# A change to a kernel

A Trainium2 kernel in Tile. Each change is traced through the code before it is run; then its result is given, and at the end why.

## The inputs

From the reference program:

~~~python
D_MODEL = 1024
BATCH = 1
SEQ = 1024
DEPTH = 1
DEC_BATCH = 8
DEC_SEQ = 1
PAST_LEN = 8192
PAGE_SIZE = 128
LRU_WIDTH = D_MODEL
LRU_BLOCKS = 16
LRU_BLOCK = LRU_WIDTH // LRU_BLOCKS
CONV_W = 4
LRU_C = 8.0
N_HEADS = 16
N_KV = 4
HEAD_DIM = D_MODEL // N_HEADS
GROUP = N_HEADS // N_KV
WINDOW = 128
Q_W = N_HEADS * HEAD_DIM
KV_W = N_KV * HEAD_DIM
N_MEM = 256
N_XHEADS = 4
XHEAD_DIM = D_MODEL // N_XHEADS
XW = N_XHEADS * XHEAD_DIM
N_BRANCH = 3
D_FF = -(-8 * D_MODEL // (3 * 256)) * 256
LN_EPS = 1e-5
ALPHA = (2 * DEPTH) ** 0.25
BETA = (8 * DEPTH) ** -0.25
COL_WIDTHS = (LRU_WIDTH, LRU_WIDTH, Q_W, KV_W, KV_W, XW, N_BRANCH * D_MODEL)
SPLIT_IDX = [int(c) for c in np.cumsum(COL_WIDTHS)[:-1]]
IN_COLS = int(sum(COL_WIDTHS))
kernel_name = "hybrid_rglru_swa_memxattn_decode_step"
_drawn_inputs = setup_inputs
def setup_inputs(seed: int = 0) -> dict:
    key = jax.random.key(seed)
    ks = iter(jax.random.split(key, 40))
    nrm = lambda shape, s=1.0: jax.random.normal(next(ks), shape, jnp.float32) * s
    L = DEPTH
    a_init = jax.random.uniform(next(ks), (L, LRU_WIDTH), jnp.float32, 0.9, 0.999)
    return {
        "x_prompt": nrm((BATCH, SEQ, D_MODEL)),
        "x_sample": nrm((DEC_BATCH, DEC_SEQ, D_MODEL)),
        "state_conv": nrm((L, DEC_BATCH, CONV_W - 1, LRU_WIDTH)),
        "state_h": nrm((L, DEC_BATCH, LRU_WIDTH)),
        "cache_win_k": nrm((L, DEC_BATCH, WINDOW, N_KV, HEAD_DIM)),
        "cache_win_v": nrm((L, DEC_BATCH, WINDOW, N_KV, HEAD_DIM)),
        "cache_mem_k": nrm((L, DEC_BATCH, N_MEM, N_XHEADS, XHEAD_DIM)),
        "cache_mem_v": nrm((L, DEC_BATCH, N_MEM, N_XHEADS, XHEAD_DIM)),
        "mem_prompt": nrm((BATCH, N_MEM, D_MODEL)),
        "w_mem_kv": nrm((L, D_MODEL, 2 * XW), D_MODEL ** -0.5),
        "w_in": nrm((L, D_MODEL, IN_COLS), D_MODEL ** -0.5),
        "b_gates": nrm((L, N_BRANCH, D_MODEL), 0.02),
        "conv_w": nrm((L, CONV_W, LRU_WIDTH), CONV_W ** -0.5),
        "conv_b": nrm((L, LRU_WIDTH), 0.02),
        "lru_wa": nrm((L, LRU_BLOCKS, LRU_BLOCK, LRU_BLOCK), LRU_BLOCK ** -0.5),
        "lru_ba": nrm((L, LRU_WIDTH), 0.02),
        "lru_wx": nrm((L, LRU_BLOCKS, LRU_BLOCK, LRU_BLOCK), LRU_BLOCK ** -0.5),
        "lru_bx": nrm((L, LRU_WIDTH), 0.02),
        "lru_lambda": jnp.log(a_init) - jnp.log1p(-a_init),
        "sinks": nrm((L, N_HEADS), 0.5),
        "w_branch": nrm((L, N_BRANCH, D_MODEL, D_MODEL), D_MODEL ** -0.5),
        "w_out": nrm((L, D_MODEL, D_MODEL), BETA * D_MODEL ** -0.5),
        "ln1_g": 1.0 + nrm((L, D_MODEL), 0.02),
        "ln1_b": nrm((L, D_MODEL), 0.02),
        "w_gate_up": nrm((L, D_MODEL, 2 * D_FF), D_MODEL ** -0.5),
        "w_down": nrm((L, D_FF, D_MODEL), BETA * D_FF ** -0.5),
        "ln2_g": 1.0 + nrm((L, D_MODEL), 0.02),
        "ln2_b": nrm((L, D_MODEL), 0.02),
    }
def setup_inputs(seed=0):
    import zlib
    import numpy as np
    out = dict(_drawn_inputs(seed))
    spreads = {}
    factors = {'b_gates': 37.608,
     'lru_ba': 8.0,
     'lru_bx': 7.369,
     'sinks': 30.685,
     'ln1_g': 2.716,
     'ln1_b': 2.797,
     'ln2_g': 7.88,
     'ln2_b': 8.752}
    for name, (base, spread) in spreads.items():
        noise = np.random.default_rng([zlib.crc32(name.encode()), seed]).standard_normal(out[name].shape)
        drawn = base * np.exp(spread * noise) if base else spread * noise
        out[name] = __import__('jax').numpy.asarray(drawn.astype(out[name].dtype))
    for name, factor in factors.items():
        out[name] = (out[name] * factor).astype(out[name].dtype)
    return out
~~~

## The kernel

This version passes the check below. Parts that the changes do not touch are left out, as marked.

~~~python
import math
from collections import deque
from contextlib import ExitStack
from functools import partial
from itertools import accumulate, chain
import concourse.bass as bass
import concourse.tile as tile
from concourse import mybir
F32 = mybir.dt.float32
F32R = mybir.dt.float32r
AF = mybir.ActivationFunctionType
ALU = mybir.AluOpType
# ... lines 13 to 29 left out
NA = 384
# ... lines 31 to 67 left out
V_BG, V_CW, V_CB, V_BA, V_BX, V_LAM = 0, 24, 56, 64, 72, 80
V_G1, V_B1, V_G2, V_B2, V_SNK, V_SNKD, V_EPS, V_N = 88, 96, 104, 112, 120, 136, 137, 138
class Builder:
# ... lines 71 to 73 left out
        self.io = io
# ... lines 75 to 88 left out
    def split_scaled(self, hi, lo, src, scale):
        nc = self.nc
        nc.scalar.mul(hi, src, scale)
        nc.vector.scalar_tensor_tensor(lo, src, scale, hi.bitcast(F32), op0=ALU.mult, op1=ALU.subtract)
# ... lines 93 to 122 left out
    def branch_rows(self, br, c):
        act = self.act.setdefault(br, [[None] * 3 for _ in range(KT)])
        t0, n = CH[c]
        for k in range(KT):
# ... lines 127 to 130 left out
            queue = self.nc.gpsimd if br != "c" and c < 2 else self.nc.sync
            queue.dma_start(lo.bitcast(F32), self.scr[br][:, k, t0:t0 + n])
# ... lines 133 to 152 left out
    def setup(self):
        nc, ctx, tc, io = self.nc, self.ctx, self.tc, self.io
        self.cst = ctx.enter_context(tc.tile_pool(name="cst", bufs=1))
# ... lines 156 to 159 left out
        self.vec = self.cst.tile([P, V_N], F32, name="vec")
        nc.vector.memset(self.ones.bitcast(F32), 1.0 / D)
        self.shift = self.cst.tile([P, P], F32R, name="shift")
        nc.vector.memset(self.shift.bitcast(F32), -1.0 / 256)
        idle = self.bank("o", "idle")[:, :P]
        for _ in range(WARM):
            nc.tensor.matmul(idle, self.ones, self.ones, start=True, stop=True)
    def load_consts(self):
        nc, io = self.nc, self.io
        nc.sync.dma_start(self.ident, io["cst"][:, 0:P])
    def zt(self, name):
        return self.z.tile([P, T], F32, tag="z", name=name, bufs=9)
    def opening(self):
        nc, io, tc = self.nc, self.io, self.tc
        for j in range(4 * len(T_ROOMS)):
            self.tp.tile([P, 4, QS], F32R, tag=f"t{j}", name=f"troom{j}", bufs=1)
        self.ts = [[None] * 7, [None] * 7]
        self.xraw, self.xt, x = {}, {}, {}
        w = {}
        def weight(u, m):
            src = io["win"][36 + 2 * u + m]
            held = u and self.t_room(4, m, f"w{u}{m}")
            for e in range(2):
                n = 512 - (u + m + e == 0) * 384
                raw = self.half_raw(src[:, e * 512:e * 512 + n], n, f"wo{u}{m}{e}")
                if u:
                    hi, lo = (a.rearrange("p k n -> p (k n)")[:, e * 512:(e + 1) * 512] for a in held)
                else:
                    hi, lo = self.half_pair(f"wo{u}{m}{e}_")
                self.split(hi[:, :n], lo[:, :n], raw[:, :n])
                if n < 512:
                    yield
                    nc.sync.dma_start(raw[:, n:], src[:, n:512])
                    self.split(hi[:, n:], lo[:, n:], raw[:, n:])
                yield [(hi[:, i:i + P], lo[:, i:i + P]) for i in range(0, 512, P)]
        def piece(q, kh, parts=(4,)):
            th, p = q // 2, q % 2
            raw = self.zt(f"x{kh}{q}")
            src = io["xQ"][kh, q]
            i = {(0, 0): 0, (1, 0): 3, (1, 1): 5}.get((kh, th))
            hi, lo = self.t_room(6 if i is None else i, p, f"t{kh}{q}")
            self.xraw[kh, th, p] = raw
            x[kh, q] = hi, lo
            if i is not None:
                self.ts[p][i] = hi, lo
            for n, k in zip(parts, accumulate(parts, initial=0)):
                cut = slice(k * QN, (k + n) * QN)
                self.x_loaded = nc.sync.dma_start(raw[:, cut], src[:, cut]).ins
                self.split(hi[:, k:k + n, :QN], lo[:, k:k + n, :QN], raw[:, cut].rearrange("p (k n) -> p k n", n=QN))
                yield
        def bank(q, u, m):
            return self.bank(("mm", "s", "t")[(2 * u + m) % 3], f"uo{u}{m}_{q}")[:, :QN]
        def rows(q, kh):
            return [tuple(a[:, k, :QN] for a in x[kh, q]) for k in range(4)]
        def gated(q, u, m, ps):
            t = self.w1.tile([P, QN], F32, tag=("p1s", "p5s")[m], name=f"uot{u}{m}_{q}", bufs=2)
            g = 2 * u + m
            nc.scalar.activation(t, ps, AF.Tanh, bias=self.hbg[:, g:g + 1], scale=0.5)
            nc.sync.dma_start(self.scr["g"][:, g, q * QN:(q + 1) * QN], t)
        def products(q, u):
            for m in range(2):
                ps = bank(q, u, m)
                self.mm3(ps, list(zip(w[u, m], rows(q, 0) + rows(q, 1))))
                gated(q, u, m, ps)
        def half(ps, kh, ws):
            for k, ((sh, sl), (xh, xl)) in enumerate(zip(ws, rows(0, kh))):
                mm = partial(nc.tensor.matmul, ps, skip_group_check=kh > 0)
                mm(sh, xh, start=kh + k == 0, stop=False)
                mm(sh, xl, start=False, stop=False)
                mm(sl, xh, start=False, stop=k == 3)
        tiles = [(u, m) for u in OPENING for m in range(2)]
        self.hbg = self.cst.tile([P, 24], F32, name="hbg")
        made = {t: weight(*t) for t in tiles}
        ps, firsts = {}, {}
        for kh in range(2):
            for n, t in enumerate(tiles):
                xs = piece(0, kh, (1, 1, 2) if kh == 0 else (2, 2)) if n == 0 else ()
                if n + kh == 0:
                    next(made[t])
                    next(xs)
                ws = next(made[t])
# ... lines 241 to 249 stand in the diff
                    gated(0, *t, ps[t])
                else:
                    firsts[t] = ws
        for q in PIECES[1:]:
            for kh in range(2):
                list(piece(q, kh))
        with tc.issue_after(self.x_loaded):
            self.load_consts()
            self.load_lru()
        for u in OPENING:
            products(PIECES[1], u)
        for p in range(2):
            self.x_sums(p)
            for u in OPENING:
                products(PIECES[2 + p], u)
    def t_room(self, i, p, name):
        at = 4 * T_ROOMS.index(i) + 2 * p
        return [self.tp.tile([P, 4, QS], F32R, tag=f"t{at + e}", name=f"{name}{x}", bufs=1) for e, x in enumerate("hl")]
    def x_keep(self, i, p, src, sign=1.0):
        hi, lo = self.t_room(i, p, f"ts{i}{p}")
        self.ts[p][i] = hi, lo
        src = src.rearrange("p (k n) -> p k n", k=4)
        split = self.split if sign > 0 else partial(self.split_scaled, scale=sign)
        split(hi[:, :, :QN], lo[:, :, :QN], src)
    def x_sums(self, p):
        nc = self.nc
        x = lambda kh, th: self.xraw[kh, th, p]
        def both(name, a, b, op=ALU.subtract):
            self.xt[name, p] = self.zt(f"{name}_{p}")
            nc.vector.tensor_tensor(self.xt[name, p], a, b, op)
            return self.xt[name, p]
        self.x_keep(1, p, both("t1", x(0, 0), x(0, 1)))
        t3 = both("t3", x(1, 1), x(0, 1))
        t2 = both("t2", t3, x(0, 0), ALU.add)
        self.x_keep(2, p, t2, -1.0)
        both("t4", t2, x(1, 0))
    def fast_load(self, u, src0, src1):
        h = D // 2
        st = {"raw": [[None, None], [None, None]], "u": u}
        def load(*halves):
            for j, e in halves:
                src = (src0, src1)[j]
                st["raw"][j][e] = self.half_raw(src[:, e * h:(e + 1) * h], h, f"ur{u}_{j}{e}")
        st["load"] = load
        return st
    def fast_quarter(self, st, i):
        nc, ((a11, a12), (a21, a22)), u = self.nc, st["raw"], st["u"]
        if i in (1, 2, 4, 5):
            src = self.ws.tile([P, D // 2], F32, tag="sum", name=f"us{u}_{i}", bufs=self.sums)
            a, b = {1: (a21, a22), 2: (st.get(1), a11), 4: (a11, a21), 5: (st.get(2), a12)}[i]
            nc.vector.tensor_add(src, a, b)
            st[i] = src
        else:
            src = {0: a11, 3: a12, 6: a22}[i]
        hi, lo = self.half_pair(f"u{u}_{i}")
        self.split(hi, lo, src)
        st["q", i] = hi, lo
    def fast_product(self, st, i, p, ts, ps, opens):
        nc = self.nc
        sh, sl = st["q", i]
        th, tl = ts[p][i]
        mm = partial(nc.tensor.matmul, ps, skip_group_check=not opens)
        for k in range(4):
            w, xh, xl = slice(k * P, (k + 1) * P), th[:, k, :QN], tl[:, k, :QN]
            mm(sh[:, w], xh, start=opens and k == 0, stop=False)
            mm(sh[:, w], xl, start=False, stop=False)
            self.last_mm = mm(sl[:, w], xh, start=False, stop=k == 3).ins
    def fast_step(self, st, i, ts, finish):
        nc, u = self.nc, st["u"]
        cols = lambda th, p: slice(HT * th + QN * p, HT * th + QN * (p + 1))
        small = lambda tag, p: self.w1.tile([P, QN], F32, tag=tag, name=f"{tag}{u}_{p}", bufs=2)
        if i == 3:
            st["za"] = self.zt(f"za{u}")
        if i == 4:
            st["zb"] = self.zt(f"zb{u}")
        for p in range(2):
            if i == 0:
                st["b", p] = self.bank("mm", f"ub{u}_{p}")[:, :QN]
            elif i == 1:
                st["d", p] = self.bank("t", f"ud{u}_{p}")[:, :QN]
            elif i == 3:
# ... lines 331 to 337 left out
            elif i == 3:
                self.last_vec = nc.vector.tensor_add(st["za"][:, cols(0, p)], c, st["s", 0, p]).ins
            elif i == 4:
                self.last_vec = nc.vector.scalar_tensor_tensor(st["zb"][:, cols(1, p)], b, -1.0, st["s", 1, p],
                                                               op0=ALU.mult, op1=ALU.subtract).ins
            elif i == 5:
# ... lines 344 to 357 left out
        nc, io, tc = self.nc, self.io, self.tc
# ... lines 359 to 399 left out
    def spill(self, z, m, name, scale):
# ... lines 401 to 403 left out
        nc.scalar.mul(hp.bitcast(F32R), zp, scale)
        nc.vector.scalar_tensor_tensor(zp.bitcast(F32R), zp, scale, hp, op0=ALU.mult, op1=ALU.subtract)
# ... lines 406 to 408 left out
        nc, io = self.nc, self.io
# ... lines 410 to 429 left out
        nc, io = self.nc, self.io
# ... lines 431 to 438 left out
        nc, io = self.nc, self.io
# ... lines 440 to 479 left out
    def mem_scores(self, h, half, q, mk):
        nc = self.nc
        out = []
        for pr in range(2):
# ... lines 484 to 493 left out
            for u in range(2):
                nc.scalar.activation(p[:, u * 256:(u + 1) * 256], s[:, u * 256:(u + 1) * 256], AF.Exp,
                                     bias=st[:, u:u + 1], scale=1.0, accum_out=st[:, 2 + u:3 + u])
# ... lines 497 to 566 left out
    def win_scores(self, kv, ops, b):
# ... lines 568 to 578 left out
        for pr in range(2):
# ... lines 580 to 585 left out
            for u in range(2):
                g = 2 * pr + u
                nc.vector.tensor_tensor_reduce(pg[g], s[:, u * 256:u * 256 + n], msk, 1.0, snk[:, g:g + 1],
                                               ALU.add, ALU.min, st[:, g:g + 1])
        for g in range(4):
            x = p[:, g, :n + 1]
            nc.scalar.activation(x, x, AF.Exp, bias=st[:, g:g + 1], scale=-1.0, accum_out=st[:, 4 + g:5 + g])
# ... lines 593 to 612 left out
    def win_values(self, kv, vs, b, pp):
# ... lines 614 to 623 left out
        for i in range(2):
            dst = self.scr["s"][:, 2 * kv + i, b * P:(b + 1) * P].rearrange("(e d) t -> d e t", e=2)
            nc.sync.dma_start(dst, ob[:, i * 256:(i + 1) * 256].rearrange("p (e t) -> p e t", e=2))
# ... lines 627 to 646 left out
    def product(self, step, br, m, c, wb, gate):
# ... lines 648 to 651 left out
        dst = self.M[m][:, t0:t0 + n]
        if step == 0:
            nc.vector.scalar_tensor_tensor(dst, t, 1.0, ps, op0=ALU.add, op1=ALU.mult)
            return
        self.last_vec = nc.vector.scalar_tensor_tensor(t, t, 1.0, ps, op0=ALU.add, op1=ALU.mult).ins
        nc.vector.tensor_add(dst, dst, t)
        if step == 2:
            hi, lo = self.hl(m, t0, n)
            self.split(hi, lo, dst)
            self.merged[m][c] = (hi, lo)
    def branch(self, step, br):
# ... lines 663 to 666 left out
        for m, c in order:
            if br == "a" and m == 0 and c:
                self.load_branch(br, c)
            elif (br, m, c) in ROWS_AT:
# ... lines 671 to 681 left out
    def lru_consts(self):
        nc = self.nc
        lam = self.vec[:, V_LAM:V_LAM + KT]
# ... lines 685 to 689 left out
        nc.vector.tensor_scalar_mul(self.nsnk, self.vec[:, V_SNK:V_SNK + 16], -1.0)
        nc.vector.tensor_scalar_mul(self.hba, self.vec[:, V_BA:V_BA + 8], 0.5)
        nc.vector.tensor_scalar_mul(self.hbx, self.vec[:, V_BX:V_BX + 8], 0.5)
        nc.vector.scalar_tensor_tensor(t, lam, -1.0, lam, op0=ALU.mult, op1=ALU.max)
        nc.scalar.activation(e, t, AF.Exp, scale=-1.0)
# ... lines 695 to 703 left out
        nc.vector.tensor_scalar(t, lam, -1.0, 0.0, op0=ALU.mult, op1=ALU.max)
        nc.vector.scalar_tensor_tensor(t, acc, 2.0, t, op0=ALU.mult, op1=ALU.add)
# ... lines 706 to 719 left out
        nc, io = self.nc, self.io
# ... lines 721 to 724 left out
    def lru(self, m, xr, yr):
        nc, io, vec = self.nc, self.io, self.vec
        col = lambda base: vec[:, base + m:base + m + 1]
# ... lines 728 to 732 left out
        nc.scalar.activation(xc, xr, AF.Identity, bias=col(V_CB), scale=cw[3])
        buf = self.scv[:, m, :, :]
        for i in (2, 1, 0):
            d = 3 - i
            stt(xc[:, d:TP], xr[:, :TP - d], cw[i], xc[:, d:TP], op0=ALU.mult, op1=ALU.add)
            stt(xc[:, TP:T], buf[:, i, :], cw[i], xc[:, TP:T], op0=ALU.mult, op1=ALU.add)
# ... lines 739 to 745 left out
        for c, (t0, n) in enumerate(THIRDS):
# ... lines 747 to 749 left out
            for j, (dst, hb) in enumerate(((a, self.hba), (ti, self.hbx))):
                ps = self.bank("o", f"g{m}_{j}_{c}")[:, :n]
                self.mm3(ps, [((wgh[:, j * P:(j + 1) * P], wgl[:, j * P:(j + 1) * P]), (xch, xcl))])
                nc.scalar.activation(dst[:, t0:t0 + n], ps, AF.Tanh, bias=hb[:, m:m + 1], scale=0.5)
                yield
        sp2, sp4n = self.sp2[:, m:m + 1], self.sp4n[:, m:m + 1]
        stt(ti, ti, 1.0, xc, op0=ALU.add, op1=ALU.mult)
        th = self.zt(f"th{m}")
        nc.scalar.activation(th, a, AF.Tanh, bias=sp2, scale=sp2)
        yield
        nc.scalar.activation(a, a, AF.Exp, bias=sp4n, scale=sp4n)
# ... lines 761 to 763 left out
        stt(th, a, 1.0, th, op0=ALU.add, op1=ALU.mult)
        yield
        stt(sq, a, 1.0, sq, op0=ALU.add, op1=ALU.mult)
        nc.gpsimd.tensor_scalar(a, th, -1.0, 1.0, op0=ALU.mult, op1=ALU.add)
        yield
        stt(ti, ti, 0.5, sq, op0=ALU.mult, op1=ALU.mult)
        yield
        nc.vector.tensor_tensor_scan(sq[:, :TP], a[:, :TP], ti[:, :TP], 0.0, op0=ALU.mult, op1=ALU.add)
# ... lines 772 to 777 left out
        nc.scalar.activation(g, yr, AF.Square, scale=GELU_A)
        yield
        stt(g, g, 1.0, yr, op0=ALU.add, op1=ALU.mult)
        nc.scalar.activation(g, g, AF.Tanh, scale=GELU_C)
        yield
        stt(g, g, 1.0, yr, op0=ALU.add, op1=ALU.mult)
        yield
        stt(g, sq, 0.5, g, op0=ALU.mult, op1=ALU.mult)
# ... lines 786 to 794 left out
    def dec_mem(self, h):
        nc, io, ph = self.nc, self.io, self.dp
# ... lines 797 to 817 left out
        for b in range(NB):
# ... lines 819 to 821 left out
            for kt in range(2):
                junk = ph.tile([P, 256], F32, tag="dj", name=f"dcj{b}_{h}_{kt}", bufs=1)
                nc.vector.scalar_tensor_tensor(junk, kk[:, kt * 256:(kt + 1) * 256], 1.0,
                                               qb[:, (b % 2) * 256:(b % 2 + 1) * 256], op0=ALU.mult, op1=ALU.mult,
# ... lines 826 to 834 left out
        nc.scalar.activation(pr, ps[:NB, :256], AF.Exp, bias=st[:NB, 0:1], scale=1.0, accum_out=st[:NB, 1:2])
# ... lines 836 to 843 left out
        for b in range(NB):
# ... lines 845 to 847 left out
            for f in range(2):
                junk = ph.tile([P, 256], F32, tag="dj", name=f"dcw{b}_{h}_{f}", bufs=1)
                nc.vector.scalar_tensor_tensor(junk, vv[:, f * 256:(f + 1) * 256], 1.0,
                                               pb[:, (b % 2) * 256:(b % 2 + 1) * 256], op0=ALU.mult, op1=ALU.mult,
# ... lines 852 to 854 left out
    def dec_heads(self, dst, src, to):
        nc = self.nc
        half = lambda r: slice(r * 64, r * 64 + 64)
        for e in range(2):
            for r in range(2):
                for j in range(2):
                    m = 4 * j + 2 * e
                    if to:
                        nc.vector.tensor_copy(dst[half(e), :, j, e, r::2].rearrange("p b i -> p i b"),
                                              src[half(r), m:m + 2, :])
                    else:
                        nc.scalar.copy(dst[half(r), m:m + 2, :], src[half(e), :, j, e, r::2].rearrange("p b i -> p i b"))
    def dec_load(self, what):
        nc, io, kd = self.nc, self.io, self.kd.rearrange("p (m b) -> p m b", b=NB)
# ... lines 869 to 880 left out
        nc, io, dp = self.nc, self.io, self.dp
# ... lines 882 to 901 left out
    def dec_win_softmax(self):
        nc, dp = self.nc, self.dp
        ps = self.bank("mm", "dst")
# ... lines 905 to 907 left out
        snk = self.vec[:, V_SNKD:V_SNKD + 1]
# ... lines 909 to 911 left out
        nc.scalar.activation(pr, ps[:, :P], AF.Exp, bias=st[:, 0:1], scale=1.0, accum_out=st[:, 1:2])
        nc.scalar.activation(st[:, 2:3], snk, AF.Exp, bias=st[:, 0:1], scale=1.0)
# ... lines 914 to 920 left out
        nc, io, dp = self.nc, self.io, self.dp
# ... lines 922 to 960 left out
    def layer_norm(self, c, r, s1, gcol, emit, name, late=False, bank="o"):
# ... lines 962 to 969 left out
            nc.scalar.activation(sq, r[m], AF.Square)
            if m:
                nc.vector.tensor_add(s2, s2, sq)
            if m % 4 == 3:
                yield
        var = self.col_mean(s2, n, f"{name}va{c}", bank)
        rs = ph.tile([P, CW], F32, tag="s2", name=f"{name}rs{c}", bufs=1)[:, :n]
        nc.scalar.activation(rs, var, AF.Sqrt, bias=self.vec[:, V_EPS:V_EPS + 1])
        if late:
            yield
        nc.vector.reciprocal(rs, rs)
        for m in range(KT):
            nc.vector.scalar_tensor_tensor(r[m], r[m], self.vec[:, gcol + m:gcol + m + 1], rs, op0=ALU.mult,
                                           op1=ALU.mult)
            emit(m, r[m])
            if m == 3:
                yield
    def norm_step(self):
        if self.norm is not None:
            with self.tc.issue_after(self.last_mm):
                next(self.norm, None)
    def norm_start(self, norm):
        self.norm = norm
        next(norm)
    def last_layer_norm(self, n, r, product, gcol, emit, view):
        nc, ph = self.nc, self.ph
        ones = self.ones.bitcast(F32)
        tile_ = lambda tag, name, bufs: view(ph.tile([P, n], F32, tag=tag, name=name, bufs=bufs))
        s1, s2 = tile_("s1", "ls1", 1), tile_("s2", "ls2", 1)
        hi, lo = (view(ph.tile([P, n], F32R, tag=f"c0{e}", name=f"c0{e}", bufs=1)) for e in "hl")
        e1, e2 = (view(self.bank("t", x)[:, :n]) for x in ("le1", "le2"))
        def account(m):
            sq = s2 if m == 0 else tile_("sq", f"lsq{m}", 2)
            nc.scalar.activation(sq, r[m], AF.Square)
            if m == 7:
                return sq
            if m == 1:
                nc.vector.tensor_add(s1, r[0], r[1])
            elif m:
                nc.vector.tensor_add(s1, s1, r[m])
            if m:
                nc.gpsimd.tensor_add(s2, s2, sq)
        for m in range(KT):
            ps = view(product(m, m < LATE))
            if m in LAST_AT:
                with self.behind_weights():
                    self.norm_step()
            if m >= LATE:
                nc.tensor.matmul(ps, self.shift, hi, start=False, stop=False)
                nc.tensor.matmul(ps, self.shift, lo, start=False, stop=True)
            nc.vector.scalar_tensor_tensor(r[m], r[m], ALPHA, ps, op0=ALU.mult, op1=ALU.add)
            if m == 1:
                s = tile_("xres", "lc0", 2)
                nc.vector.tensor_add(s, r[0], r[1])
                self.split(hi, lo, s)
            elif m == LATE - 1:
                with self.tc.issue_after(self.last_mm):
                    c0 = view(self.bank("o", "c0")[:, :n])
                    nc.tensor.matmul(c0, self.shift, hi, start=True, stop=False)
                    nc.tensor.matmul(c0, self.shift, lo, start=False, stop=True)
                for k in range(LATE):
                    nc.vector.tensor_add(r[k], c0, r[k])
                    account(k)
            elif m >= LATE:
                sq = account(m)
        nc.tensor.matmul(e1, ones, s1, start=True, stop=False)
        nc.tensor.matmul(e2, ones, s2, start=True, stop=False)
        nc.tensor.matmul(e1, ones, r[7], start=False, stop=True)
        nc.tensor.matmul(e2, ones, sq, start=False, stop=True)
        mu, rs = tile_("xres", "lmu", 2), tile_("gt", "lrs", 1)
        nc.scalar.activation(rs, e1, AF.Square)
        nc.scalar.copy(mu, e1)
        nc.vector.tensor_sub(rs, e2, rs)
        nc.scalar.activation(rs, rs, AF.Sqrt, bias=self.vec[:, V_EPS:V_EPS + 1])
        for m in (0, 3, 4, 5, 6, 7, 2):
            (nc.gpsimd if m else nc.vector).tensor_sub(r[m], r[m], mu)
        last = nc.vector.reciprocal(rs, rs).ins
        self.norm_step()
        for m in (0, 3, 4, 5, 6, 1, 7, 2):
            with self.tc.issue_after(last):
# ... lines 1050 to 1056 stand in the diff
        self.norm = None
        w = [None] * KT
        for c, (t0, n) in enumerate(CH):
            s1 = ph.tile([P, CW], F32, tag="s1", name=f"o1s{c}", bufs=1)[:, :n]
            rs = []
            for m in range(KT):
                if c == 0:
                    w[m] = self.resident(io["wout"][m], KT, f"wo{m}", 0)
                ps = self.mm_res(w[m], merged, c, f"op{m}_{c}", tag=("mm", "s")[m % 2])
                if m in NORM_AT:
                    self.norm_step()
                xr = ph.tile([P, CW], F32, tag="xres", name=f"xres{m}_{c}", bufs=2)[:, :n]
                nc.sync.dma_start(xr, io["xT"][:, m, t0:t0 + n])
                nc.scalar.mul(xr, xr, ALPHA)
                r = self.accs[m][:, t0:t0 + n]
                self.last_vec = nc.vector.scalar_tensor_tensor(r, ps, 0.5, xr, op0=ALU.mult, op1=ALU.add).ins
                if m == 1:
                    nc.vector.tensor_add(s1, rs[0], r)
                elif m > 1:
                    nc.vector.tensor_add(s1, s1, r)
                rs.append(r)
                self.sum_turn(6, 4)
            def emit(m, v, t0=t0, n=n):
                hi, lo = self.hl(m, t0, n)
                nc.scalar.activation(v, v, AF.Identity, bias=self.vec[:, V_B1 + m:V_B1 + m + 1])
                self.split(hi, lo, v)
            self.norm_start(self.layer_norm(c, rs, s1, V_G1, emit, "n1"))
    def direct_units(self):
        nc, io = self.nc, self.io
        def held(src, n, name):
            out = []
            for e in range(2):
                raw = self.half_raw(src[:, e * 512:(e + 1) * 512], 512, f"{name}r{e}_")
                hi, lo = (self.tp.tile([P, HT], F32R, tag="t", name=f"{name}{x}{e}_", bufs=32)[:, :512] for x in "hl")
                self.split(hi, lo, raw)
                out += [(hi[:, i:i + P], lo[:, i:i + P]) for i in range(0, 512, P)]
            return out
        def piece(f, q, wg, wu):
            t0, n = DIRECT_AT[q]
            act = [self.hl(k, t0, n) for k in range(KT)]
            pg, pu = (self.bank(tag, f"f{x}{f}_{q}")[:, :n] for tag, x in ((("s", "t")[q % 2], "g"), ("mm", "u")))
            self.mm3(pg, list(zip(wg, act)))
            for _ in range(2):
                self.norm_step()
            t = self.w1.tile([P, 264], F32, tag="gt", name=f"ft{f}_{q}", bufs=2)[:, :n]
            nc.scalar.activation(t, pg, AF.Tanh, scale=0.5)
            nc.vector.scalar_tensor_tensor(t, t, 1.0, pg, op0=ALU.add, op1=ALU.mult)
            self.mm3(pu, list(zip(wu, act)))
            nc.vector.scalar_tensor_tensor(t, pu, 0.5, t, op0=ALU.mult, op1=ALU.mult)
            nc.sync.dma_start(self.scf[f][:, t0:t0 + n], t)
        w = {}
        for f in DIRECT:
            make = self.weights if f == 0 else held
            w[f] = [make(io["wgu"][x + f], D, f"wf{x}_{f}") for x in (0, NF)]
        self.ht = [[None] * 4 for _ in range(7)]
        for n, m, q in ((0, 0, 0), (3, 4, 0), (5, 4, 1)):
            self.ht[n] = [[self.hl(m + k, (q + 2 * p) * QN, QN) for p in range(2)] for k in range(4)]
        for q in range(4):
            for f in DIRECT:
                piece(f, q, *w[f])
            yield
    def h_sums(self, i):
        nc = self.nc
        def room(i, k):
            return tuple(self.tp.tile([P, HT], F32R, tag="t", name=f"h{i}_{k}{x}", bufs=32) for x in "hl")
        def pair(i, k, src, sign=1.0, own=None):
            hi, lo = own or room(i, k)
            self.ht[i][k] = [(hi[:, o:o + QN], lo[:, o:o + QN]) for o in (0, QN)]
            (self.split if sign > 0 else partial(self.split_scaled, scale=sign))(hi, lo, src)
        wide = lambda name, k: self.cb.tile([P, HT], F32, tag="w", name=f"{name}{k}", bufs=6)
        two = lambda a: a.rearrange("p (q n) -> p q n", q=2)
        x = lambda kh, th, k: self.accs[4 * kh + k].rearrange("p (q h n) -> p q h n", q=2, h=2)[:, :, th, :]
        if i == 2:
            self.t2 = [None] * 4
            own = [[room(i, k) for k in range(4)] for i in (2, 4)]
        for k in range(4):
            if i == 1:
                t1 = wide("t1", k)
                nc.vector.tensor_sub(two(t1), x(0, 0, k), x(0, 1, k))
                pair(1, k, t1)
            elif i == 2:
# ... lines 1138 to 1147 left out
    def unit_step(self, st, i):
        nc, f = self.nc, st["u"]
        small = lambda tag, p: self.w2.tile([P, QN], F32, tag=tag, name=f"{tag}{f}_{p}", bufs=2)
        for p in range(2):
            if i == 0:
                st["b", p] = self.bank("mm", f"fb{f}_{p}")[:, :QN]
            elif i == 1:
                st["d", p] = self.bank("t", f"fd{f}_{p}")[:, :QN]
            elif i == 3:
# ... lines 1157 to 1178 left out
            elif i == 3:
                self.last_vec = nc.vector.tensor_add(za[:, lo_], c, st["s", 0, p]).ins
            elif i == 4:
                st["zb", p] = small("zb", p)
                self.last_vec = nc.vector.scalar_tensor_tensor(st["zb", p], b, -0.5, st["s", 1, p],
                                                               op0=ALU.mult, op1=ALU.subtract).ins
            elif self.held is None:
# ... lines 1186 to 1188 left out
    def unit_end(self, st, i, p, f, za, t, b, d):
        nc, lo_, hi_ = self.nc, slice(0, QN), slice(QN, HT)
        if i == 5:
            nc.vector.tensor_add(za[:, hi_], d, st["s", 2, p])
            nc.scalar.activation(t, za, AF.Tanh, scale=0.5)
            nc.vector.scalar_tensor_tensor(t, t, 1.0, za, op0=ALU.add, op1=ALU.mult)
            nc.vector.tensor_mul(t[:, hi_], t[:, hi_], st["zb", p])
        else:
            self.last_vec = nc.vector.scalar_tensor_tensor(t[:, lo_], b, -0.5, t[:, lo_], op0=ALU.mult, op1=ALU.mult).ins
# ... lines 1198 to 1200 left out
    def sum_turn(self, period, at):
# ... lines 1202 to 1204 left out
        elif n == at and self.sum_job:
# ... lines 1206 to 1228 left out
    def row_sums(self, k, x00, x01, x10, x11, t1, t4, queue):
# ... lines 1230 to 1232 left out
        nc.vector.scalar_tensor_tensor(x00, x01, -1.0, x00, op0=ALU.mult, op1=ALU.subtract)
        nc.vector.scalar_tensor_tensor(t4, x00, -1.0, x10, op0=ALU.mult, op1=ALU.subtract)
        for i, a in ((1, t1), (4, x01), (2, x00), (6, t4)):
            queue.dma_start(self.scs[k][:, ROW_AT[i] * NA:(ROW_AT[i] + 1) * NA], a)
# ... lines 1237 to 1244 left out
        io, st = self.io, {}
# ... lines 1246 to 1283 left out
        yield
    def row_pair(self, side, k, name, src, n):
        hi, lo = (self.gd.tile([P, NA], F32R, tag=f"{side}{2 * k + e}", name=f"g{x}{name}", bufs=1)[:, :n]
                  for e, x in enumerate("hl"))
        dst = lo.bitcast(F32)
        self.nc.gpsimd.dma_start(dst.rearrange("p (q n) -> p q n", q=2) if n != NA else dst, src)
        self.row_cast = self.split(hi, lo, dst)
        return hi, lo
    def down_row(self, i, k, side):
        if i in ROW_AT:
            src = self.scs[k][:, ROW_AT[i] * NA:(ROW_AT[i] + 1) * NA]
        else:
            f, o = {0: (k, 0), 3: (k + KD, 0), 5: (k + KD, HT)}[i]
            src = self.scf[f][:, o:o + NA]
        return self.row_pair(side, k, f"{i}_{k}", src, NA)
    def last_row(self, f):
        src = self.scf[f].rearrange("p (q n) -> p q n", q=2)[:, :, NA:]
        return self.row_pair("ba"[f // KD], f % KD, f"c_{f}", src, 2 * NC)
    def kept(self, i, j, e):
        return self.gd.tile([P, DOWN_PIECES[e][1] * P], F32R, tag=f"k{i}{j}{e}", name=f"wk{i}_{j}_{e}", bufs=1)
    def down_weights(self, i, j, e):
        k0, nk = DOWN_PIECES[e]
        o, n = k0 * P, nk * P
        if i in SUM_AT:
            src = self.scw[j][:, SUM_AT[i], o:o + n]
        else:
            o += (i > 0) * KD * P
            src = self.io["wdn"][2 * j + (i == 6)][:, o:o + n]
        raw = self.half_raw(src, n, f"wd{i}_{j}_{e}r")
        if i in KEPT:
            hi = self.wpool.tile([P, D // 2], F32R, tag="qh", name=f"wd{i}_{j}_{e}h", bufs=5)
            lo = self.lows[i, j, e] = self.kept(i, j, e)
        else:
            hi, lo = self.half_pair(f"wd{i}_{j}_{e}")
        self.cast_w, self.sub_w = self.split(hi[:, :n], lo[:, :n], raw[:, :n]), self.last_sub
        return hi, lo
    def weights_of(self, kind, *at):
        if kind == "l":
            return self.last_weights(*at)
        return self.first_weights.get(at) or self.down_weights(*at)
    def behind_weights(self):
        held = ExitStack()
        held.enter_context(self.tc.issue_after(self.cast_w))
        held.enter_context(self.tc.issue_after(self.sub_w))
        return held
    def last_weights(self, m, kh, e):
        k0, nk = DOWN_PIECES[e]
        o, n = (kh * KD + k0) * P, nk * P
        raw = self.half_raw(self.io["wdn"][m][:, o:o + n], n, f"wl{m}_{kh}_{e}r")
        i = (0, 3, None, 6)[2 * (m % 2) + kh]
        if i is None:
            hi, lo = self.half_pair(f"wl{m}_{kh}_{e}")
            self.cast_w, self.sub_w = self.split(hi[:, :n], lo[:, :n], raw[:, :n]), self.last_sub
        else:
            hi, lo = self.wpool.tile([P, D // 2], F32R, tag="qh", name=f"wl{m}_{kh}_{e}h", bufs=5), self.lows[i, m // 2, e]
            self.cast_w = self.nc.scalar.copy(hi[:, :n], raw[:, :n]).ins
        return hi, lo
    def rooms(self):
        side = lambda x, ks: [(f"{x}{2 * k + e}", NA) for k in ks for e in range(2)]
        low = lambda i, js: [(f"k{i}{j}{e}", DOWN_PIECES[e][1] * P) for j in js for e in range(3)]
        for tag, n in (low(6, range(4)) + low(3, (0,)) + low(0, range(4)) + side("a", range(8, KD)) + low(3, (1, 2, 3))
                       + side("b", range(KD)) + [("pad", 64)] + side("a", range(8))):
            self.gd.tile([P, n], F32R, tag=tag, name=f"room_{tag}", bufs=1)
    def down_begin(self):
        self.norm, self.lows = None, {}
        self.rooms()
        first = partial(self.down_row, DOWN_ORDER[0])
        self.first_rows = [first(k, "a") for k in range(8)]
        self.first_weights = {(DOWN_ORDER[0], 0, e): self.down_weights(DOWN_ORDER[0], 0, e) for e in range(3)}
        with self.tc.issue_after(self.row_cast):
            self.first_weights.update({(DOWN_ORDER[0], 1, e): self.down_weights(DOWN_ORDER[0], 1, e) for e in range(3)})
            for held in self.held:
                held()
        self.first_rows += [first(k, "a") for k in range(8, KD)]
    def down(self):
        nc, io, ph = self.nc, self.io, self.ph
        at = (0, HT)
        r = [[a[:, o:o + NA] for a in self.accs] for o in at]
        act = self.first_rows
        banks = {}
# ... lines 1364 to 1372 stand in the diff
            m += 2 * j
            dst = r[side][m]
            if i in (0, 2):
                nc.vector.scalar_tensor_tensor(dst, dst, ALPHA, ps, op0=ALU.mult, op1=ALU.add)
            elif i in (1, 6):
                nc.vector.scalar_tensor_tensor(dst, dst, ALPHA, ps, op0=ALU.mult, op1=ALU.subtract)
            elif i == 4:
                nc.vector.tensor_sub(dst, dst, ps)
            else:
                nc.vector.tensor_add(dst, dst, ps)
            if i in (3, 4, 5, 6):
                done[side].append(dst)
                if len(done[side]) == 2:
                    nc.vector.tensor_add(s1[side], *done[side])
                elif len(done[side]) > 2:
                    nc.vector.tensor_add(s1[side], s1[side], dst)
        def norm_of(side):
            emit = emit_to(lambda m: io["o_y"][:, m, at[side]:at[side] + NA])
            self.norm_start(self.layer_norm(side, r[side], s1[side], V_G2, emit, "n2", True, "t"))
        halves = [(m, 0) for m in range(EARLY)] + [(m, kh) for m in range(KT) for kh in range(m < EARLY, 2)]
        pieces = [("d", i, j) for i in DOWN_ORDER for j in range(KT // 2)] + [("l", *h) for h in halves]
        pieces = deque((*p, e) for p in pieces for e in range(len(DOWN_PIECES)))
        ready = deque()
        def fetch():
            if pieces:
                ready.append(self.weights_of(*pieces.popleft()))
            return ready
        for _ in range(2):
            fetch()
        last = [None] * NF
        for n, i in enumerate(DOWN_ORDER):
            ahead = deque(range(KD))
            nxt = [None] * KD
            for j in range(KT // 2):
                opens = i in (0, 1, 3)
                if opens:
                    tag = ("mm", "o", "mm", "mm")[j] if i == 0 else "st"[j % 2]
                    banks["b" if i == 0 else "c", j] = self.bank(tag, f"dl{i}_{j}")[:, :NA]
                ps = banks["b" if i in (0, 2, 4, 6) else "c", j]
                mm = partial(nc.tensor.matmul, ps, skip_group_check=not opens)
                for e, (k0, nk) in enumerate(DOWN_PIECES):
                    wh, wl = fetch().popleft()
                    for k in range(k0, k0 + nk):
                        w = slice((k - k0) * P, (k - k0 + 1) * P)
                        xh, xl = act[k]
                        mm(wh[:, w], xh, start=opens and k == 0, stop=False)
                        mm(wh[:, w], xl, start=False, stop=False)
                        self.last_mm = mm(wl[:, w], xh, start=False, stop=k == KD - 1).ins
                    with self.behind_weights():
                        if ahead:
                            k = ahead.popleft()
                            if i == 6:
                                last[k] = self.last_row(k)
                            else:
                                nxt[k] = self.down_row(DOWN_ORDER[n + 1], k, "ba"[n % 2])
                        if i == 6 and (j, e) in ((1, 2), (2, 2)):
                            self.norm_step()
                evict(i, j, ps)
            act = nxt
            if i == 0:
                self.last_sums()
            if i == 4:
                norm_of(1)
        later = deque(range(KD, NF))
        open_ = {}
        def half(m, kh, ps, closes):
            for e, (k0, nk) in enumerate(DOWN_PIECES):
                wh, wl = fetch().popleft()
                if later:
                    f = later.popleft()
                    with self.behind_weights():
                        last[f] = self.last_row(f)
                for k in range(k0, k0 + nk):
                    w = slice((k - k0) * P, (k - k0 + 1) * P)
                    xh, xl = last[kh * KD + k]
                    nc.tensor.matmul(ps, wh[:, w], xh, start=kh + k == 0, stop=False)
                    nc.tensor.matmul(ps, wh[:, w], xl, start=False, stop=False)
                    self.last_mm = nc.tensor.matmul(ps, wl[:, w], xh, start=False,
                                                    stop=closes and kh == 1 and k == KD - 1).ins
        for m in range(EARLY):
# ... lines 1453 to 1468 left out
        nc, tc, io = self.nc, self.tc, self.io
# ... lines 1470 to 1561 left out
class Finish:
# ... lines 1563 to 1567 left out
    def late(self, dst, ps):
        if self.b.held is not None:
            self.b.held.append(partial(self.late_now, dst, ps))
        else:
            self.late_now(dst, ps)
# ... lines 1573 to 1577 left out
    def late_now(self, dst, ps):
        nc, b = self.b.nc, self.b
        if self.kind == "gate":
            m = 2 * self.j + 1
            b.last_late = nc.scalar.activation(dst, ps, AF.Tanh, bias=b.hbg[:, m:m + 1], scale=-0.5).ins
        else:
            b.last_late = nc.scalar.mul(dst, ps, -1.0).ins
# ... lines 1585 to 1587 left out
    def done_steps(self, za, zb):
        nc, b, io, j = self.b.nc, self.b, self.b.io, self.j
        if self.kind == "gate":
            for z, m in ((za, 2 * j), (zb[:, HT:], 2 * j + 1)):
                nc.scalar.activation(z, z, AF.Tanh, bias=b.hbg[:, m:m + 1], scale=0.5)
            for e, z in enumerate((za, zb)):
                nc.sync.dma_start(b.scr["g"][:, 2 * j + e, :], z)
        elif self.kind == "lru":
            b.side[0].append(b.lru(j, za, zb))
        elif self.kind == "v":
            b.side[0].append(b.v_rows((za, zb)))
        else:
            scale = {"xq": 1.0 / 16.0, "q": 0.125, "k": 1.0}[self.kind]
            sign = -1.0 if self.kind == "q" else 1.0
            dec = {"xq": b.qdc, "q": b.qds, "k": b.kd}[self.kind]
            for e, z in enumerate((za, zb)):
                m = 2 * j + e
                nc.scalar.mul(dec[:, m * NB:(m + 1) * NB], z[:, TP:T], scale)
                if self.kind == "k":
                    nc.sync.dma_start(io["o_pwk"][:, m, :], z[:, TP - P:TP])
                b.spill(z, m, self.kind, sign * scale)
            if self.kind == "xq":
                b.side[1].append(b.dec_mem(j))
_INS = {
    "xT": (P, KT, T), "xQ": (2, 4, P, 4 * QN), "memT": (P, KT * NM), "wmk": (KT, P, D), "wmv": (8, P, D), "win": (60, P, D),
    "wbr": (24, P, D), "wout": (KT, P, D), "wgu": (2 * NF, P, D), "wdn": (KT, P, NF * P), "wlru": (KT, P, 256),
    "vec": (P, V_N), "cst": (P, P + 256), "scv": (P, KT, 3, NB), "sh": (P, KT, NB), "cwk": (NB, P, 256),
# ... lines 1615 to 1621 left out
def _pack(i):
# ... lines 1623 to 1652 left out
    o["vec"] = np.concatenate(
# ... lines 1654 to 1681 left out
def _program():
    import concourse.bacc as bacc
    nc = bacc.Bacc("TRN2", target_bir_lowering=False, num_devices=1, dynamic_dma_scratch_size=1024)
    io = {n: nc.dram_tensor(n, s, F32, kind="ExternalInput").ap() for n, s in _INS.items()}
    io.update({n: nc.dram_tensor(n, s, F32, kind="ExternalOutput").ap() for n, s in _OUTS.items()})
# ... lines 1687 to 1695 left out
~~~

## The check

Each version is built for the chip and then run in the instruction-level simulator with its race detector on. The run must end, and the outputs must be finite and agree with the reference within bounds. A version can fail by a data race, a semaphore race, a deadlock, NaN or inf, wrong values, a read of memory that it has not written, or a refusal by the build. The simulator fills memory that was never written with NaN and refuses most reads of bytes that still belong to an earlier tile. Tile gives a tile its slot at its first write; tiles of one tag take their slots in the order in which the code first writes them, while other ready work may be reordered; a deadlock over slots is found when the kernel is built. The race detector takes semaphore waits and drains, with what follows from them, as order. Queue order serves between TensorE's matmuls and transposes, except in the row-tile case below; on another engine it does not order a compute instruction's write after an earlier compute instruction's read, whatever the distance. It also counts as data races, when nothing orders them, two engines on one PSUM bank and 32-partition quadrant, reads included; two matmuls from different row tiles of one tiling mode into one bank and quadrant; and two Pool instructions in which different Q7 cores both read or both write the same 16 partitions, the cores being counted from each operand's start partition. A wait on an engine's compute instruction covers its earlier compute instructions. Most reads of SBUF or PSUM bytes last written under another tensor's name are refused, padding included.

## Change 1, to the kernel above

~~~diff
--- before.py
+++ after.py
@@ -241,9 +241,9 @@
                 list(xs)
                 if kh == 0:
                     ps[t] = bank(0, *t)
-                    if n == 3:
-                        nc.sync.dma_start(self.vec, io["vec"])
-                        nc.vector.tensor_scalar_mul(self.hbg, self.vec[:, V_BG:V_BG + 24], 0.5)
+                if kh and n == 0:
+                    nc.sync.dma_start(self.vec, io["vec"])
+                    nc.vector.tensor_scalar_mul(self.hbg, self.vec[:, V_BG:V_BG + 24], 0.5)
                 half(ps[t], kh, ws)
                 if kh:
                     w[t] = firsts[t] + ws
@@ -1050,7 +1050,7 @@
                 if m == 1:
                     nc.vector.tensor_sub(r[m], r[m], mu)
                 last = nc.vector.tensor_mul(r[m], r[m], rs).ins
-            emit(m, r[m], self.vec[:, gcol + m:gcol + m + 1])
+            emit(m, r[m], self.vec[:, gcol + m:gcol + m + 1], m in (7, 2), nc.gpsimd if m in (4, 1) else nc.sync)
     def out_proj(self, merged):
         nc, io, ph = self.nc, self.io, self.ph
         self.accs = [self.acc.tile([P, T], F32, tag="acc", name=f"acc{m}", bufs=8) for m in range(KT)]
@@ -1364,9 +1364,13 @@
         s1 = [ph.tile([P, CW], F32, tag=f"s1{x}", name=f"o2s{x}", bufs=1)[:, :NA] for x in range(2)]
         done = [[], []]
         def emit_to(dst):
-            def emit(m, v, scale=1.0):
-                nc.scalar.activation(v, v, AF.Identity, bias=self.vec[:, V_B2 + m:V_B2 + m + 1], scale=scale)
-                nc.sync.dma_start(dst(m), v)
+            def emit(m, v, scale=1.0, short=False, queue=nc.sync):
+                bias = self.vec[:, V_B2 + m:V_B2 + m + 1]
+                if short:
+                    nc.vector.tensor_scalar(v, v, scale, bias, op0=ALU.mult, op1=ALU.add)
+                else:
+                    nc.scalar.activation(v, v, AF.Identity, bias=bias, scale=scale)
+                queue.dma_start(dst(m), v)
             return emit
         def evict(i, j, ps):
             side, m = {0: (0, 0), 3: (0, 0), 2: (1, 0), 5: (1, 0), 1: (1, 1), 4: (1, 1), 6: (0, 1)}[i]
~~~

### Trace

1. The diff by hunk.
 - `opening`: the load of `self.vec` (cst pool, [P, 138]) and the product into `self.hbg` ([P, 24]) move from `kh == 0, n == 3` to `kh == 1, n == 0`, before `half`.
 - `last_layer_norm`: `emit` gets two more positional arguments, `short` for m in (7, 2), and a queue, Pool for m in (4, 1), otherwise sync.
 - `emit_to.emit`: takes `short` and `queue`; the short arm does scale and bias on VectorE in place, and the store goes out on `queue`.
 - No pool tag, bank, shape or tile count changes.

2. The moved load: is `hbg` read before it is written? Its readers in `opening` are in `gated`: `nc.scalar.activation(t, ps, AF.Tanh, bias=self.hbg[:, g:g + 1], scale=0.5)`.
 - Trip kh=0, n=0: `ps[t] = bank(0, *t)`, then `half(ps[t], 0, ws)`, then `firsts[t] = ws`. No `gated` call occurs.
 - Trip kh=0, last n: the same branch; `hbg` is neither written nor read.
 - Trip kh=1, n=0: the weight half and the x piece come first, then `dma_start(self.vec, ...)`, `tensor_scalar_mul(self.hbg, ...)`, `half(ps[t], 1, ws)`, `w[t] = firsts[t] + ws`, and only then `gated(0, *t, ps[t])`.
 - Trip kh=1, n=1 onwards: the condition `kh and n == 0` is false, so there is no second load.
 The write precedes the first read in trace order, so Tile records a read after write and supplies the wait. All 24 columns are written before the first Tanh.

3. Is another part of `vec` read in the interval between the old and new places? That interval holds only the rest of kh=0 and the start of kh=1: `weight`, `piece`, `split`, `half`. The printed bodies of `weight`, `piece` and `half` name neither `vec` nor `hbg`. The other printed readers (`lru_consts`, `lru`, `layer_norm`, `last_layer_norm`, `dec_win_softmax` and the `emit` of `out_proj` and of `emit_to`) are generators or calls that come after `load_lru`, itself called after the PIECES loop. All 138 columns come from the one DMA, under the name `vec`. Closed by order.

4. Can the move make a wait cycle? The vec DMA has no earlier accessor of `vec` to wait for, and `cst` has bufs=1 with one tile of that name. On the sync queue it stands behind the loads of kh=0 and of weight half n=0 of kh=1. None of those loads, nor the earlier `split` calls that read their tiles, needs `hbg`. The VectorE product waits for the vec DMA; later splits on VectorE may queue behind it, but the vec DMA needs none of them. The accumulators in `ps[t]` wait for `gated` to be released, and `gated` waits for its matmuls and `hbg`, both earlier. No edge returns.

5. Accumulation groups: does the move change a bank's group? `half` still opens with `start=kh + k == 0` and closes with its last matmul in kh=1; the bank allocation stays in the kh=0 arm. The indentation of `if kh and n == 0` is at the level of `if kh == 0`, so `half` still runs in both arms. Nothing altered there.

6. The call of `emit` in `last_layer_norm`. The signature is `emit(m, v, scale=1.0, short=False, queue=nc.sync)`; the call passes m, v, a [P, 1] column of `vec`, a boolean and an engine, five positionals. The line that hands `emit` to `last_layer_norm` is left out; the previous three-argument call fits `emit_to`'s result, and no other printed `emit` takes a scale. `out_proj`'s own `emit` goes through `layer_norm`, whose `emit(m, r[m])` is untouched, as is the default arm for `norm_of`. The default `nc.sync` resolves, because `down` binds `nc` first.

7. The short arm by hand. Loop order is 0, 3, 4, 5, 6, 1, 7, 2. For m=7: `tensor_mul(r[7], r[7], rs)`, then `tensor_scalar(v, v, scale, bias, op0=mult, op1=add)` gives v·g + b, the value of Identity(scale·in + bias) before. Operands are SBUF, fp32; both pointer scalars are fp32, which meets the Trainium skill's Vector engine rule that two [P, 1] scalars share a dtype. Input and output coincide exactly, so no half overlaps the other half's elements. The read of r[7] after the multiply on the same engine needs a semaphore; Tile tracks both accesses and gives it. For m=2, the last trip, the same holds.
 Does `issue_after(last)` tangle? `emit` stands outside the `with`. `last` after m=7 is the multiply of 7; the multiply of 2 follows that, and r[2] is disjoint from r[7]. No cycle.

8. The Pool stores for m=4 and m=1. Pool's earlier work here, after its adds into `s2`, is `tensor_sub` of m = 3, 4, 5, 6, 7, 2 (0 goes to VectorE, 1 to VectorE in the loop). The subtractions need `mu` and their own r[m], and none needs the Identity of m=4, so a store waiting on ScalarE's Identity of m=4 holds up no producer of that Identity: r[4] goes Pool sub, VectorE multiply, ScalarE, DMA. For r[1] no Pool instruction is involved. The store has equal dtypes, SBUF to DRAM, legal on SWDGE. Its shape is that of the last columns, which `last_row` already moves through `gpsimd.dma_start` as a [P, 2, NC] form, so the descriptor demand is of that kind.

9. Is there a race on `o_y` or on `r`? In `last_layer_norm` each m writes its own `[:, m, ...]` rows, in the last columns, while `norm_of`'s sync stores take the first NA columns of each half; sync and Pool queues therefore touch different DRAM bytes. Nothing printed writes r[m] after its store. The Trainium skill's DMA page says different issuing queues give no ordering, which matters for these plain stores only where they share bytes; there are none. VectorE using both ports against Pool costs time, not order.

10. Forecast. The riskiest new access is the first `gated` read of `hbg` at kh=1, n=0, closed by the product standing before `half` in the same trip. Next is the in-place `tensor_scalar`, closed by exact overlap and by matching dtypes. The left-out call site of `last_layer_norm` leaves a small remainder. A clean run is the likely result.

Verdict before the run: it passes the check (chance of passing: 92 in 100).

### Result

The version passed the check.

## Why change 1 passed

A near version read memory that it had not written, or went out of bounds:

~~~text
RuntimeError: Attempt to read data for sbuf tensor hbg_190 (id: 21) accessed memory that's uninitialized
~~~

From that version to this one:

~~~diff
--- before.py
+++ after.py
@@ -242,5 +242,5 @@
                 if kh == 0:
                     ps[t] = bank(0, *t)
-                elif n == 1:
+                if kh and n == 0:
                     nc.sync.dma_start(self.vec, io["vec"])
                     nc.vector.tensor_scalar_mul(self.hbg, self.vec[:, V_BG:V_BG + 24], 0.5)
@@ -1051,5 +1051,5 @@
                     nc.vector.tensor_sub(r[m], r[m], mu)
                 last = nc.vector.tensor_mul(r[m], r[m], rs).ins
-            emit(m, r[m], self.vec[:, gcol + m:gcol + m + 1])
+            emit(m, r[m], self.vec[:, gcol + m:gcol + m + 1], m in (7, 2), nc.gpsimd if m in (4, 1) else nc.sync)
     def out_proj(self, merged):
         nc, io, ph = self.nc, self.io, self.ph
@@ -1365,7 +1365,11 @@
         done = [[], []]
         def emit_to(dst):
-            def emit(m, v, scale=1.0):
-                nc.scalar.activation(v, v, AF.Identity, bias=self.vec[:, V_B2 + m:V_B2 + m + 1], scale=scale)
-                nc.sync.dma_start(dst(m), v)
+            def emit(m, v, scale=1.0, short=False, queue=nc.sync):
+                bias = self.vec[:, V_B2 + m:V_B2 + m + 1]
+                if short:
+                    nc.vector.tensor_scalar(v, v, scale, bias, op0=ALU.mult, op1=ALU.add)
+                else:
+                    nc.scalar.activation(v, v, AF.Identity, bias=bias, scale=scale)
+                queue.dma_start(dst(m), v)
             return emit
         def evict(i, j, ps):
~~~

The place most easily broken is the first read of `hbg`. In the second pass (`kh == 1`), the trip for the first tile, `n == 0`, ends in `gated(0, *t, ps[t])`, whose Tanh takes `bias=self.hbg[:, g:g + 1]`. In this version `if kh and n == 0:` puts the vec load and `nc.vector.tensor_scalar_mul(self.hbg, ...)` before `half` and `gated` of that same trip, so the write is traced first and Tile makes the read wait for it.

The near version had `elif n == 1:` under `if kh == 0:`, so the load ran at `kh == 1, n == 1`, one trip after the first `gated` had read the bias. Its message names the tensor: `hbg_190` "accessed memory that's uninitialized". The message does not name the reader; it is likely that first Tanh. Tile orders accesses as the code traces them and cannot make a read wait for a write that comes later in the code; this rule follows from the code and the message together.

The remaining edits keep the arithmetic: `tensor_scalar` with mult then add gives the same scale and bias as the Identity activation, and the Pool queue carries equal-dtype stores to `dst(m)`, one for each `m`; the call that supplies this `dst` is not printed.

The trace in hindsight. The forecast was right. Step 2 decided it: it ran the trips for `kh` 0 and 1 and found the product that fills `hbg` ahead of the first Tanh. The near version's message confirms that this order is what matters. One clause of step 5 is false: `half` passes `stop=k == 3` in both passes, so its last matmul in kh=0 carries the stop as well as the one in kh=1. The change leaves those flags as they were, so that step's conclusion stands. Step 3 rested on left-out parts when it placed the other readers of `vec`, and step 6 on the left-out call of `last_layer_norm`; step 8 took the store's shape as known although that call is not printed. The pass settles these doubts for the simulator only: the five-argument call binds, and the two Pool stores and two VectorE epilogues end with right values. A chip was not run.

To carry over. When a load that fills a constant is moved within a nested loop, find the exact trip of its first reader and check that the write is traced earlier in that trip or before it.
